# A change to a kernel

A Trainium2 kernel in Tile for eight cores. Each change is traced through the code before it is run; then its result is given, and at the end why.

## The inputs

From the reference program:

~~~python
D_MODEL = 1024
BATCH = 1
SEQ = 2048
DEPTH = 1
CHUNK = 64
POOL_WIDTH = D_MODEL // 2
N_POOL_GROUPS = 4
POOL_GROUP = POOL_WIDTH // N_POOL_GROUPS
POOL_WINDOWS = (2, 4, 8, 16)
CONV_WIDTH = D_MODEL // 2
CONV_K = 3
N_BRANCHES = 2
N_EXPERTS = 64
TOP_K = 8
EXPERT_HIDDEN = 256
SHARED_HIDDEN = 256
ROUTED_SCALE = 2.5
ROW_BLOCK = 128
EPS = 1e-6
IN_COLS = POOL_WIDTH + 3 * CONV_WIDTH + N_BRANCHES * D_MODEL
kernel_name = "hybrid_pool_shortconv_moe_block"
_drawn_inputs = setup_float32
def setup_float32(seed: int = 0) -> dict:
    key = jax.random.key(0)
    ks = jax.random.split(key, 24)
    f32 = jnp.float32
    nrm = lambda k, shape, fan_in: jax.random.normal(k, shape, f32) * (fan_in ** -0.5)
    d = D_MODEL
    return {
        "x": jax.random.normal(ks[0], (BATCH, SEQ, d), f32),
        "g_mix": 1.0 + 0.05 * jax.random.normal(ks[1], (d,), f32),
        "w_in": nrm(ks[2], (d, IN_COLS), d),
        "b_gate": 0.05 * jax.random.normal(ks[3], (N_BRANCHES * d,), f32),
        "w_pool_group": nrm(ks[4], (N_POOL_GROUPS, POOL_GROUP, POOL_GROUP), POOL_GROUP),
        "pool_scale": 1.0 + 0.1 * jax.random.normal(ks[5], (POOL_WIDTH,), f32),
        "w_pool_out": nrm(ks[6], (POOL_WIDTH, d), POOL_WIDTH),
        "conv_w": nrm(ks[7], (CONV_K, CONV_WIDTH), CONV_K),
        "w_conv_out": nrm(ks[8], (CONV_WIDTH, d), CONV_WIDTH),
        "w_o": nrm(ks[9], (d, d), d),
        "g_ffn": 1.0 + 0.05 * jax.random.normal(ks[10], (d,), f32),
        "w_router": nrm(ks[11], (d, N_EXPERTS), d),
        "router_bias": 0.01 * jax.random.normal(ks[12], (N_EXPERTS,), f32),
        "e_gate": nrm(ks[13], (N_EXPERTS, d, EXPERT_HIDDEN), d),
        "e_up": nrm(ks[14], (N_EXPERTS, d, EXPERT_HIDDEN), d),
        "e_down": nrm(ks[15], (N_EXPERTS, EXPERT_HIDDEN, d), EXPERT_HIDDEN),
        "s_gate": nrm(ks[16], (d, SHARED_HIDDEN), d),
        "s_up": nrm(ks[17], (d, SHARED_HIDDEN), d),
        "s_down": nrm(ks[18], (SHARED_HIDDEN, d), SHARED_HIDDEN),
        "g_final": 1.0 + 0.05 * jax.random.normal(ks[19], (d,), f32),
    }
def setup_float32(seed=0):
    import zlib
    import numpy as np
    out = dict(_drawn_inputs(seed))
    spreads = {}
    factors = {}
    for name, (base, spread) in spreads.items():
        noise = np.random.default_rng([zlib.crc32(name.encode()), seed]).standard_normal(out[name].shape)
        drawn = base * np.exp(spread * noise) if base else spread * noise
        out[name] = __import__('jax').numpy.asarray(drawn.astype(out[name].dtype))
    for name, factor in factors.items():
        out[name] = (out[name] * factor).astype(out[name].dtype)
    return out
def setup_inputs():
    return {k: jnp.asarray(v).astype(jnp.bfloat16) for k, v in setup_float32(0).items()}
~~~

## The kernel

This version passes the check below.

~~~python
import contextlib
import numpy as np
import concourse.bass as bass
import concourse.tile as tile
from concourse import mybir
from concourse.libnrt import PhysicalAddress, get_dma_mask_from_physical, logical_to_physical_core_id
from concourse.kernels.custom_comms.mesh import (
    tile_mesh_allgather_device,
    tile_mesh_alltoall_device,
    tile_mesh_einops_device,
)
F32 = mybir.dt.float32
F16 = mybir.dt.float16
BF16 = mybir.dt.bfloat16
I32 = mybir.dt.int32
U32 = mybir.dt.uint32
U16 = mybir.dt.uint16
ALU = mybir.AluOpType
ACTF = mybir.ActivationFunctionType
AXX = mybir.AxisListType.X
GROUPS = [list(range(8))]
EPS = 1e-6
TPC = 256
HALO = 16
NT = TPC + HALO
WINDOWS = (2, 4, 8, 16)
NE = 8
BASE = 1088
R1 = 1152
R2 = R1 + 1024
ROWS = R2 + 256
SLOTS = {1: 128, 2: 128, 3: 96, 4: 128}
P2 = 7
def input_shard_spec():
    allax = ("core_a", "core_b", "hbm")
    return {
        "e_gate": (allax, None, None),
        "e_up": (allax, None, None),
        "e_down": (allax, None, None),
    }
def _consts():
    p = np.arange(128)
    c = {}
    c["ident"] = np.eye(128, dtype=np.float16)
    c["repl"] = (p[None, :] % 16 == p[:, None] // 8).astype(np.float16)
    c["tri"] = (p[:, None] < p[None, :]).astype(np.float16)
    r8 = np.arange(8)
    tok = np.stack([r8[None, :] * 128 + p[:, None], R1 + r8[None, :] * 128 + p[:, None]], 1) - BASE
    c["tok"] = tok.reshape(128, 16).astype(np.float16)
    c["iotaA"] = np.broadcast_to(np.arange(32)[None, :, None], (128, 32, 8)).reshape(128, 256).astype(np.float16)
    ib = np.where(np.arange(8) < P2, np.arange(8), 500)
    c["iotaB"] = np.broadcast_to(ib[None, :, None], (128, 8, 8)).reshape(128, 64).astype(np.float16)
    f = np.zeros((128, 96), np.float32)
    f[:, 0:64] = (np.arange(64) % 8 != 0)[None, :]
    f[:, 64:72] = (np.arange(8)[None, :] == (p[:, None] // 32 + 4 * (p[:, None] // 16 % 2)))
    f[:, 72] = p - 64
    f[:, 73] = p + R2 - BASE
    f[:, 74] = p + R2 + 128 + 64
    f[:, 75] = p + R2 + 64
    f[:, 76] = p + 1024 + 64
    f[:, 80:88] = (np.arange(8)[None, :] == p[:, None] % 8)
    c["cf"] = f
    tab = np.zeros((8, 80), np.float32)
    for core in range(8):
        for gi, w in enumerate(WINDOWS):
            t = np.arange(16) + core * 256
            tab[core, gi * 16:gi * 16 + 16] = 1.0 / np.minimum(t + 1, w)
        tab[core, 64] = 1.0 if core > 0 else 0.0
    c["tab"] = tab
    return c
def kernel(tc, ins, outs, dbg=None):
    nc = tc.nc
    out = outs[0]
    cst = _consts()
    d_ident = nc.inline_tensor(cst["ident"], name="c_ident")
    d_tri = nc.inline_tensor(cst["tri"], name="c_tri")
    d_repl = nc.inline_tensor(cst["repl"], name="c_repl")
    d_tok = nc.inline_tensor(cst["tok"], name="c_tok")
    d_ia = nc.inline_tensor(cst["iotaA"], name="c_ia")
    d_ib = nc.inline_tensor(cst["iotaB"], name="c_ib")
    d_cf = nc.inline_tensor(cst["cf"], name="c_f")
    d_tab = nc.inline_tensor(cst["tab"], name="c_tab")
    acc = nc.dram_tensor("acc_rows", [ROWS, 1024], BF16)
    hrows = nc.dram_tensor("h_rows", [ROWS, 1024], F16)
    pid = nc.sync.partition_id()
    pid_act = nc.scalar.partition_id()
    def dump(name, ap):
        if dbg is not None:
            t = nc.dram_tensor("dbg_" + name, list(ap.shape), ap.dtype)
            nc.sync.dma_start(out=t[tuple(slice(None) for _ in ap.shape)], in_=ap)
    with (
        tc.tile_pool(name="w4", bufs=1) as wpool,
        tc.tile_pool(name="const", bufs=1) as cp,
        tc.tile_pool(name="keep", bufs=1) as kp,
        tc.tile_pool(name="psum", bufs=8, space=bass.MemoryType.PSUM) as pp,
        contextlib.ExitStack() as stk,
    ):
        lp = stk.enter_context(tc.tile_pool(name="lists", bufs=1))
        stk_a = stk.enter_context(contextlib.ExitStack())
        ap_ = stk_a.enter_context(tc.tile_pool(name="act", bufs=1))
        wk = stk_a.enter_context(tc.tile_pool(name="work", bufs=2))
        def w4():
            return wpool.tile([128, 2048], BF16, name="w4", tag="w4", bufs=24)
        def ps():
            return pp.tile([128, 512], F32, name="ps", tag="ps")
        xt = ap_.tile([128, 2, 1024], BF16, name="xt")
        xh = wk.tile([16, 1024], BF16, name="xh", tag="hlo", bufs=1)
        x2d = ins["x"].rearrange("b s d -> (b s) d")
        nc.sync.dma_start(out=xt[:], in_=x2d[bass.ds(pid * 256, 256), :].rearrange("(t p) d -> p t d", p=128))
        nc.sync.dma_start(out=xh[:], in_=x2d[bass.ds((pid * 256 + 2032) % 2048, 16), :])
        ident = cp.tile([128, 128], F16, name="ident")
        tri = cp.tile([128, 128], F16, name="tri")
        tok = cp.tile([128, 2, 8], F16, name="tok")
        iota_a = cp.tile([128, 32, 8], F16, name="iota_a")
        iota_b = cp.tile([128, 8, 8], F16, name="iota_b")
        cf = cp.tile([128, 96], F32, name="cf")
        tab = cp.tile([128, 80], F32, name="tab")
        repl = cp.tile([128, 128], F16, name="repl")
        vec_bf = cp.tile([128, 8], BF16, name="vec_bf")
        vrow = cp.tile([32, 128], BF16, name="vrow")
        vec = cp.tile([128, 48], F32, name="vec")
        nc.scalar.dma_start(out=ident[:], in_=d_ident[:, :])
        nc.scalar.dma_start(out=tab[:], in_=d_tab[bass.ds(pid_act, 1), :].to_broadcast([128, 80]))
        nc.scalar.dma_start(out=vec_bf[:], in_=ins["g_mix"].rearrange("(p k) -> p k", k=8))
        nc.gpsimd.dma_start(out=vrow[0:16, :], in_=ins["b_gate"].rearrange("(m p) -> m p", p=128))
        nc.gpsimd.dma_start(out=vrow[16:20, :], in_=ins["pool_scale"].rearrange("(m p) -> m p", p=128))
        nc.gpsimd.dma_start(out=vrow[20:32, :], in_=ins["conv_w"].rearrange("j (m p) -> (j m) p", p=128))
        nc.vector.tensor_copy(out=vec[:, 0:8], in_=vec_bf[:])
        pv_ = ps()
        nc.tensor.matmul(pv_[:, 0:32], lhsT=vrow[:], rhs=ident[0:32, 0:32], start=True, stop=True)
        nc.vector.tensor_copy(out=vec[:, 16:48], in_=pv_[:, 0:32])
        gm = lambda k: vec[:, k:k + 1]
        gmask = cp.tile([128, 8], F32, name="gmask")
        nc.vector.tensor_scalar(out=gmask[:], in0=vec[:, 0:8], scalar1=tab[:, 64:65], scalar2=None, op0=ALU.mult)
        win = ins["w_in"].rearrange("(p k) c -> p k c", k=8)
        w_in_t = {}
        chain = []
        def paced(ins_):
            if len(chain) >= 2:
                tc.add_manual_dep(ins_.ins, chain[-2].ins.name, mybir.DependencyInfo(mybir.DependencyClass.Sync, mybir.DependencyReason.DATA), reason="pace")
            chain.append(ins_)
        def load_win(ch):
            t = w4()
            nc.sync.dma_start(out=t[:].rearrange("p (k c) -> p k c", k=8), in_=win[:, :, ch * 256:(ch + 1) * 256])
            w_in_t[ch] = t
        order = [0, 4, 6, 5, 7, 1, 2, 3] + list(range(8, 16))
        wgrp = cp.tile([128, 4, 128], BF16, name="wgrp")
        for ch in order[:8]:
            load_win(ch)
            if ch == 0:
                nc.scalar.dma_start(out=wgrp[:], in_=ins["w_pool_group"].rearrange("g c d -> c g d"))
        wpo = [w4() for _ in range(2)]
        for i in range(2):
            nc.sync.dma_start(out=wpo[i][:].rearrange("p (k c) -> p k c", k=2),
                              in_=ins["w_pool_out"].rearrange("(k p) c -> p k c", p=128)[:, 2 * i:2 * i + 2, :])
        wco = [w4() for _ in range(2)]
        for i in range(2):
            nc.sync.dma_start(out=wco[i][:].rearrange("p (k c) -> p k c", k=2),
                              in_=ins["w_conv_out"].rearrange("(k p) c -> p k c", p=128)[:, 2 * i:2 * i + 2, :])
        for ch in order[8:]:
            load_win(ch)
        wo = [w4() for _ in range(4)]
        for i in range(4):
            nc.sync.dma_start(out=wo[i][:].rearrange("p (k c) -> p k c", k=2),
                              in_=ins["w_o"].rearrange("(k p) c -> p k c", p=128)[:, 2 * i:2 * i + 2, :])
        wr = cp.tile([128, 8, 64], BF16, name="wr")
        nc.sync.dma_start(out=wr[:], in_=ins["w_router"].rearrange("(p k) e -> p k e", k=8))
        rb = cp.tile([128, 64], BF16, name="rb")
        gffn = cp.tile([128, 1024], BF16, name="gffn")
        gfin = cp.tile([128, 1024], BF16, name="gfin")
        nc.sync.dma_start(out=gffn[:], in_=ins["g_ffn"].rearrange("(o d) -> o d", o=1).to_broadcast([128, 1024]))
        nc.sync.dma_start(out=rb[:], in_=ins["router_bias"].rearrange("(o e) -> o e", o=1).to_broadcast([128, 64]))
        nc.sync.dma_start(out=cf[:], in_=d_cf[:, :])
        nc.sync.dma_start(out=tri[:], in_=d_tri[:, :])
        nc.sync.dma_start(out=repl[:], in_=d_repl[:, :])
        nc.sync.dma_start(out=tok[:].rearrange("p t r -> p (t r)"), in_=d_tok[:, :])
        nc.sync.dma_start(out=iota_a[:].rearrange("p q e -> p (q e)"), in_=d_ia[:, :])
        nc.sync.dma_start(out=iota_b[:].rearrange("p q e -> p (q e)"), in_=d_ib[:, :])
        sg, su, sd = w4(), w4(), w4()
        nc.sync.dma_start(out=sg[:], in_=ins["s_gate"].rearrange("(p k) h -> p (k h)", k=8))
        nc.sync.dma_start(out=su[:], in_=ins["s_up"].rearrange("(p k) h -> p (k h)", k=8))
        nc.sync.dma_start(out=sd[:], in_=ins["s_down"].rearrange("(p k) h -> p (k h)", k=2))
        zero = lp.tile([128, 1024], BF16, name="zero")
        nc.gpsimd.memset(zero[:], 0.0)
        nc.sync.dma_start(out=hrows[1024:R1, :], in_=zero[:].bitcast(F16))
        for i in range(R2, ROWS, 128):
            nc.sync.dma_start(out=hrows[i:i + 128, :], in_=zero[:].bitcast(F16))
        ewg, ewu, ewd = [], [], []
        for e in range(NE):
            a, b_, d_ = w4(), w4(), w4()
            paced(nc.sync.dma_start(out=a[:], in_=ins["e_gate"][e].rearrange("(p k) h -> p (k h)", k=8)))
            paced(nc.sync.dma_start(out=b_[:], in_=ins["e_up"][e].rearrange("(p k) h -> p (k h)", k=8)))
            paced(nc.sync.dma_start(out=d_[:], in_=ins["e_down"][e].rearrange("(p k) h -> p (k h)", k=2)))
            ewg.append(a)
            ewu.append(b_)
            ewd.append(d_)
        for i in range(0, ROWS, 256):
            n = min(256, ROWS - i)
            paced(nc.sync.dma_start(out=acc[i:i + n, :].rearrange("(i p) d -> p i d", p=128), in_=zero[:].unsqueeze(1).to_broadcast([128, n // 128, 1024])))
        nc.sync.dma_start(out=gfin[:], in_=ins["g_final"].rearrange("(o d) -> o d", o=1).to_broadcast([128, 1024]))
        mhalf = cp.tile([128, 4], F32, name="mhalf")
        nc.gpsimd.memset(mhalf[:], -0.5)
        def rfac(dst, ss, n):
            nc.vector.tensor_scalar(out=dst, in0=ss, scalar1=1.0 / 1024, scalar2=EPS, op0=ALU.mult, op1=ALU.add)
            nc.gpsimd.tensor_tensor(out=dst, in0=dst, in1=mhalf[:, 0:n], op=ALU.pow)
        ss = cp.tile([128, 4], F32, name="ss")
        nc.vector.memset(ss[:], 1.0)
        warm = cp.tile([128, 1], F32, name="warm")
        nc.scalar.activation(out=warm[:], in_=mhalf[:, 0:1], func=ACTF.Sigmoid)
        junk = wk.tile([128, 1024], BF16, name="junk", tag="junk", bufs=1)
        junk2 = wk.tile([128, 1024], BF16, name="junk2", tag="h2l", bufs=1)
        nc.scalar.activation(out=junk[:], in_=xt[:, 0, :], func=ACTF.Square, accum_out=ss[:, 0:1])
        nc.vector.scalar_tensor_tensor(out=junk2[:], in0=xt[:, 1, :], scalar=1.0, in1=xt[:, 1, :], op0=ALU.mult, op1=ALU.mult, accum_out=ss[:, 1:2])
        nc.scalar.activation(out=junk[:16, :], in_=xh[:, :], func=ACTF.Square, accum_out=ss[:16, 2:3])
        rr = cp.tile([128, 4], F32, name="rr")
        rfac(rr[:, 0:3], ss[:, 0:3], 3)
        diag = cp.tile([128, 3, 128], F16, name="diag")
        for t in range(3):
            nc.vector.tensor_scalar(out=diag[:, t, :], in0=ident[:], scalar1=rr[:, t:t + 1], scalar2=None, op0=ALU.mult)
        hT = ap_.tile([128, 8, NT], F16, name="hT")
        for k in range(8):
            p = ps()
            nc.tensor.matmul(p[:, 0:16], lhsT=xh[:].rearrange("t (p k) -> t p k", k=8)[:, :, k], rhs=diag[0:16, 2, 0:16], start=True, stop=True)
            for t in range(2):
                nc.tensor.matmul(p[:, 16 + t * 128:144 + t * 128], lhsT=xt[:, t, :].rearrange("t (p k) -> t p k", k=8)[:, :, k],
                                 rhs=diag[:, t, :], start=True, stop=True)
            nc.vector.tensor_scalar(out=hT[:, k, 0:16], in0=p[:, 0:16], scalar1=gmask[:, k:k + 1], scalar2=None, op0=ALU.mult)
            if k % 2:
                nc.vector.tensor_scalar(out=hT[:, k, 16:NT], in0=p[:, 16:NT], scalar1=gm(k), scalar2=None, op0=ALU.mult)
            else:
                nc.scalar.activation(out=hT[:, k, 16:NT], in_=p[:, 16:NT], func=ACTF.Copy, scale=gm(k))
        dump("hT", hT[:])
        def proj(ct, halo):
            lo = 0 if halo else HALO
            w = w_in_t[ct // 2][:].rearrange("p (k c) -> p k c", k=8)
            p = ps()
            for k in range(8):
                nc.tensor.matmul(p[:, lo:NT], lhsT=w[:, k, (ct % 2) * 128:(ct % 2) * 128 + 128], rhs=hT[:, k, lo:NT],
                                 start=(k == 0), stop=(k == 7))
            return p
        mixed = ap_.tile([128, 4, TPC], F16, name="mixed")
        def pool_in(g):
            p = proj(g, True)
            u = wk.tile([128, NT], F32, name="u", tag="u", bufs=2)
            nc.scalar.copy(out=u[:], in_=p[:, 0:NT])
            prev = u
            for lv in range(g + 1):
                sh = 1 << lv
                cur = wk.tile([128, NT], F32, name="s", tag="s", bufs=2)
                valid = 2 * sh - 1
                nc.vector.tensor_tensor(out=cur[:, valid:NT], in0=prev[:, valid:NT], in1=prev[:, valid - sh:NT - sh], op=ALU.add)
                prev = cur
            po = wk.tile([128, TPC], F16, name="po", tag="po", bufs=4)
            first = wk.tile([128, 16], F32, name="first", tag="first", bufs=2)
            nc.vector.tensor_tensor(out=first[:], in0=prev[:, 16:32], in1=tab[:, g * 16:g * 16 + 16], op=ALU.mult)
            nc.vector.tensor_tensor(out=po[:, 0:16], in0=first[:], in1=u[:, 16:32], op=ALU.subtract)
            nc.vector.scalar_tensor_tensor(out=po[:, 16:TPC], in0=prev[:, 32:NT], scalar=1.0 / WINDOWS[g], in1=u[:, 32:NT],
                                           op0=ALU.mult, op1=ALU.subtract)
            return po
        def pool_mix(g, po):
            pm = ps()
            nc.tensor.matmul(pm[:, 0:TPC], lhsT=wgrp[:, g, :], rhs=po[:], start=True, stop=True)
            nc.scalar.activation(out=mixed[:, g, :], in_=pm[:, 0:TPC], func=ACTF.Copy, scale=vec[:, 32 + g:33 + g])
        conv = ap_.tile([128, 4, TPC], F16, name="conv")
        def conv_in(c):
            pg = proj(8 + c, True)
            gcs = wk.tile([128, NT], F32, name="gcs", tag="u", bufs=2)
            nc.scalar.copy(out=gcs[:], in_=pg[:, 0:NT])
            pv = proj(12 + c, True)
            cv = wk.tile([128, NT], F32, name="cv", tag="cv", bufs=2)
            nc.vector.tensor_tensor(out=cv[:], in0=pv[:, 0:NT], in1=gcs[:], op=ALU.mult)
            t1 = wk.tile([128, TPC], F32, name="t1", tag="t1", bufs=2)
            nc.vector.tensor_scalar(out=t1[:], in0=cv[:, 14:14 + TPC], scalar1=vec[:, 36 + c:37 + c], scalar2=None, op0=ALU.mult)
            t2 = wk.tile([128, TPC], F32, name="t2", tag="t1", bufs=2)
            nc.vector.scalar_tensor_tensor(out=t2[:], in0=cv[:, 15:15 + TPC], scalar=vec[:, 40 + c:41 + c], in1=t1[:], op0=ALU.mult, op1=ALU.add)
            t3 = wk.tile([128, TPC], F32, name="t3", tag="t3", bufs=4)
            nc.vector.scalar_tensor_tensor(out=t3[:], in0=cv[:, 16:16 + TPC], scalar=vec[:, 44 + c:45 + c], in1=t2[:], op0=ALU.mult, op1=ALU.add)
            return t3
        def conv_mix(c, t3):
            pb = proj(4 + c, False)
            nc.vector.tensor_tensor(out=conv[:, c, :], in0=pb[:, HALO:NT], in1=t3[:], op=ALU.mult)
        pos_ = [pool_in(g) for g in range(2)]
        t3s = [conv_in(0)]
        for g in range(2):
            pool_mix(g, pos_[g])
        t3s += [conv_in(c) for c in range(1, 4)]
        pos_ += [pool_in(g) for g in range(2, 4)]
        for c in range(4):
            conv_mix(c, t3s[c])
        for g in range(2, 4):
            pool_mix(g, pos_[g])
        dump("conv", conv[:])
        x1 = kp.tile([128, 2, 1024], F32, name="x1")
        hrow = ap_.tile([128, 2, 1024], F16, name="hrow")
        h2T = ap_.tile([128, 2, 8, 128], F16, name="h2T")
        wm16 = kp.tile([64, 2, 128], F16, name="wm16")
        ss2 = cp.tile([128, 2], F32, name="ss2")
        r2 = cp.tile([128, 2], F32, name="r2")
        def merge(t, out):
            mg = ap_.tile([128, 8, 128], F16, name="merged", tag="merged", bufs=2)
            out.append(mg)
            tl = HALO + t * 128
            for m in range(8):
                pgt, pbr = ps(), ps()
                gt = wk.tile([128, 2, 128], F32, name="gt", tag="gt", bufs=2)
                for br in range(2):
                    ct = 16 + br * 8 + m
                    w = w_in_t[ct // 2][:].rearrange("p (k c) -> p k c", k=8)
                    for k in range(8):
                        nc.tensor.matmul(pgt[:, br * 128:br * 128 + 128], lhsT=w[:, k, (ct % 2) * 128:(ct % 2) * 128 + 128],
                                         rhs=hT[:, k, tl:tl + 128], start=(k == 0), stop=(k == 7))
                for br in range(2):
                    nc.scalar.activation(out=gt[:, br, :], in_=pgt[:, br * 128:br * 128 + 128], func=ACTF.Sigmoid,
                                         bias=vec[:, 16 + br * 8 + m:17 + br * 8 + m])
                for br, (wsrc, act) in enumerate(((wpo, mixed), (wco, conv))):
                    for k in range(4):
                        nc.tensor.matmul(pbr[:, br * 128:br * 128 + 128],
                                         lhsT=wsrc[k // 2][:, (k % 2) * 1024 + m * 128:(k % 2) * 1024 + m * 128 + 128],
                                         rhs=act[:, k, t * 128:t * 128 + 128], start=(k == 0), stop=(k == 3))
                pr = wk.tile([128, 2, 128], F32, name="pr", tag="pr", bufs=2)
                nc.vector.tensor_tensor(out=pr[:].rearrange("p b t -> p (b t)"), in0=pbr[:, 0:256], in1=gt[:].rearrange("p b t -> p (b t)"), op=ALU.mult)
                nc.gpsimd.tensor_tensor(out=mg[:, m, :], in0=pr[:, 0, :], in1=pr[:, 1, :], op=ALU.add)
                yield
        def out_proj(t, mg):
            pn = [ps(), ps()]
            for ks in (range(7), range(7, 8)):
                for n in range(2):
                    for k in ks:
                        nc.tensor.matmul(pn[n][:], lhsT=mg[:, k, :], rhs=wo[k // 2][:, (k % 2) * 1024 + n * 512:(k % 2) * 1024 + n * 512 + 512],
                                         start=(k == 0), stop=(k == 7))
                yield
            for n in range(2):
                nc.vector.tensor_tensor(out=x1[:, t, n * 512:(n + 1) * 512], in0=pn[n][:], in1=xt[:, t, n * 512:(n + 1) * 512], op=ALU.add)
        def norm2(t):
            junk = wk.tile([128, 1024], BF16, name="junk", tag="junk", bufs=1)
            nc.scalar.activation(out=junk[:], in_=x1[:, t, :], func=ACTF.Square, accum_out=ss2[:, t:t + 1])
            rfac(r2[:, t:t + 1], ss2[:, t:t + 1], 1)
            h2f = wk.tile([128, 1024], F32, name="h2f", tag="h2f", bufs=1)
            hlo = wk.tile([128, 1024], F16, name="hlo", tag="hlo", bufs=1)
            h2l = wk.tile([128, 8, 128], F16, name="h2l", tag="h2l", bufs=1)
            nc.vector.scalar_tensor_tensor(out=h2f[:], in0=x1[:, t, :], scalar=r2[:, t:t + 1], in1=gffn[:], op0=ALU.mult, op1=ALU.mult)
            nc.scalar.copy(out=hrow[:, t, :], in_=h2f[:])
            nc.vector.tensor_tensor(out=hlo[:], in0=h2f[:], in1=hrow[:, t, :], op=ALU.subtract)
            yield
            for i, (src, dst) in enumerate(((hrow[:, t, :], h2T[:, t]), (hlo[:], h2l[:]))):
                pt = pp.tile([128, 1024], F16, name="pt", tag="ps")
                sv = src.rearrange("t (p k) -> t p k", k=8)
                for k in range(8):
                    nc.tensor.transpose(pt[:, k * 128:(k + 1) * 128], sv[:, :, k], ident[:])
                cpy = nc.vector.tensor_copy if i else nc.scalar.copy
                cpy(out=dst, in_=pt[:].rearrange("p (k t) -> p k t", k=8))
            yield
            pl = ps()
            i = 0
            for src in (h2T[:, t], h2l[:]):
                for k in range(8):
                    nc.tensor.matmul(pl[:, 0:64], lhsT=src[:, k, :], rhs=wr[:, k, :], start=(i == 0), stop=(i == 15))
                    i += 1
            sc = wk.tile([128, 64], F32, name="sc", tag="sc", bufs=2)
            nc.scalar.activation(out=sc[:], in_=pl[:, 0:64], func=ACTF.Sigmoid)
            sel = wk.tile([128, 64], F32, name="sel", tag="sel", bufs=1)
            nc.vector.tensor_tensor(out=sel[:], in0=sc[:], in1=rb[:], op=ALU.add)
            m8 = wk.tile([128, 8], F32, name="m8", tag="m8", bufs=2)
            nc.vector.max(out=m8[:], in_=sel[:])
            rp = wk.tile([128, 64], F32, name="rp", tag="rp", bufs=1)
            nc.vector.match_replace(out=rp[:], in_to_replace=m8[:], in_values=sel[:], imm_value=-1e30)
            nc.vector.tensor_tensor(out=rp[:], in0=rp[:], in1=sel[:], op=ALU.not_equal)
            wsel = wk.tile([128, 64], F32, name="wsel", tag="wsel", bufs=2)
            wsum = wk.tile([128, 1], F32, name="wsum", tag="wsum", bufs=2)
            nc.vector.scalar_tensor_tensor(out=wsel[:], in0=sc[:], scalar=1.0, in1=rp[:], op0=ALU.mult, op1=ALU.mult, accum_out=wsum[:])
            nc.vector.reciprocal(out=wsum[:], in_=wsum[:])
            w16 = lp.tile([128, 64], F16, name="w16", tag="w16", bufs=2)
            nc.vector.tensor_scalar(out=w16[:], in0=wsel[:], scalar1=wsum[:], scalar2=2.5, op0=ALU.mult, op1=ALU.mult)
            yield
            pt = pp.tile([128, 1024], F16, name="pt", tag="ps")
            nc.tensor.transpose(pt[0:64, 0:128], w16[:], ident[:])
            nc.vector.tensor_copy(out=wm16[:, t, :], in_=pt[0:64, 0:128])
        wall = lp.tile([8, 2, 8, 128], F16, name="wall")
        def send_w(t):
            tile_mesh_alltoall_device(tc, wall[:, t], wm16[:, t, :], "R (S e) t -> S e R t", replica_groups=GROUPS, stream="w%d" % t)
        def send_h(t):
            lo = t * R1
            tile_mesh_allgather_device(tc, hrows[lo:lo + 1024, :].rearrange("(r p) d -> r p d", r=8), hrow[:, t, :],
                                       "R p f -> S R p f", replica_groups=GROUPS, stream="h%d" % t)
        def ffn_hidden(pool, wg, wu, rhs_of_k, n, tag, by_sigmoid=False):
            pgate, pup = ps(), ps()
            for w, p in ((wg, pgate), (wu, pup)):
                wv = w[:].rearrange("p (k h two) -> p k h two", k=8, two=2)
                for mt in range(2):
                    for k in range(8):
                        nc.tensor.matmul(p[:, mt * n:(mt + 1) * n], lhsT=wv[:, k, :, mt], rhs=rhs_of_k(k), start=(k == 0), stop=(k == 7))
            sl = pool.tile([128, 2 * n], F32, name="sl", tag="sl" + tag, bufs=2)
            hid = pool.tile([128, 2, n], BF16, name="hid", tag="hid" + tag, bufs=2)
            if by_sigmoid:
                sg_ = pool.tile([128, 2 * n], F32, name="sg_", tag="sl" + tag, bufs=2)
                nc.scalar.activation(out=sg_[:], in_=pgate[:, 0:2 * n], func=ACTF.Sigmoid)
                nc.vector.tensor_tensor(out=sl[:], in0=pgate[:, 0:2 * n], in1=sg_[:], op=ALU.mult)
            else:
                nc.scalar.activation(out=sl[:], in_=pgate[:, 0:2 * n], func=ACTF.Silu)
            nc.vector.tensor_tensor(out=hid[:].rearrange("p m t -> p (m t)"), in0=pup[:, 0:2 * n], in1=sl[:], op=ALU.mult)
            return hid
        def shared_expert(t):
            hid = ffn_hidden(wk, sg, su, lambda k: h2T[:, t, k, :], 128, "s", by_sigmoid=True)
            yield
            for n in range(2):
                p = ps()
                for k in range(2):
                    nc.tensor.matmul(p[:], lhsT=hid[:, k, :], rhs=sd[:, k * 1024 + n * 512:k * 1024 + n * 512 + 512], start=(k == 0), stop=(k == 1))
                xs = x1[:, t, n * 512:(n + 1) * 512]
                nc.vector.tensor_tensor(out=xs, in0=p[:], in1=xs, op=ALU.add)
        ones = cp.tile([128, 128], F16, name="ones")
        nc.vector.memset(ones[:], 1.0)
        qh = lp.tile([128, 2, 64], F16, name="qh")
        colh = lp.tile([128, 2, 64], F16, name="colh")
        idw = lp.tile([128, 2, 2, 64], F16, name="idw")
        incl = lp.tile([128, 2, 64], F32, name="incl")
        over = lp.tile([128, 8], F32, name="over")
        need = lp.tile([128, 8], F32, name="need")
        skip = lp.tile([128, 8], F32, name="skip")
        most = lp.tile([128, 1], I32, name="most")
        A = [lp.tile([128, 8, 256], F16, name="A%d" % t) for t in range(2)]
        def positions(t):
            pt = pp.tile([128, 1024], F16, name="pt", tag="ps")
            for r in range(8):
                nc.tensor.transpose(pt[:, r * 8:(r + 1) * 8], wall[:, t, r, :], ident[0:8, 0:8])
            w_t = lp.tile([128, 64], F16, name="w_t", tag="w_t", bufs=2)
            nc.vector.tensor_copy(out=w_t[:].rearrange("p (e r) -> p e r", e=8), in_=pt[:, 0:64].rearrange("p (r e) -> p e r", e=8))
            nc.scalar.copy(out=idw[:, t, 1, :], in_=pt[:, 0:64])
            nc.scalar.copy(out=idw[:, t, 0, :].rearrange("p (r e) -> p r e", e=8), in_=tok[:, t, :].unsqueeze(2).to_broadcast([128, 8, 8]))
            msk = lp.tile([128, 64], F16, name="msk", tag="msk", bufs=2)
            nc.vector.tensor_scalar(out=msk[:], in0=w_t[:], scalar1=0.0, scalar2=None, op0=ALU.is_gt)
            yield
            ptri, pcnt = ps(), ps()
            nc.tensor.matmul(pcnt[:, 0:64], lhsT=ones[:], rhs=msk[:], start=True, stop=True)
            nc.tensor.matmul(ptri[:, 0:64], lhsT=tri[:], rhs=msk[:], start=True, stop=True)
            nc.vector.tensor_tensor_scan(out=incl[:, t, :], data0=cf[:, 0:64], data1=pcnt[:, 0:64], initial=0.0, op0=ALU.mult, op1=ALU.add)
            tot = incl[:, t, :].rearrange("p (e r) -> p e r", e=8)[:, :, 7]
            p1 = lp.tile([128, 64], F32, name="p1", tag="p1", bufs=2)
            p2 = lp.tile([128, 64], F32, name="p2", tag="p2", bufs=2)
            nc.vector.scalar_tensor_tensor(out=p1[:], in0=msk[:], scalar=-8192.0, in1=incl[:, t, :], op0=ALU.mult, op1=ALU.add)
            nc.vector.scalar_tensor_tensor(out=p2[:], in0=p1[:], scalar=8192.0, in1=pcnt[:, 0:64], op0=ALU.add, op1=ALU.subtract)
            if t == 0:
                nc.vector.tensor_scalar(out=over[:], in0=tot, scalar1=-128.0, scalar2=0.0, op0=ALU.add, op1=ALU.max)
                nc.vector.tensor_scalar(out=skip[:], in0=over[:], scalar1=128.0, scalar2=96.0, op0=ALU.is_gt, op1=ALU.mult)
                nc.vector.tensor_tensor(out=over[:], in0=over[:], in1=skip[:], op=ALU.add)
            else:
                nc.vector.tensor_tensor(out=p2[:].rearrange("p (e r) -> p e r", e=8), in0=p2[:].rearrange("p (e r) -> p e r", e=8),
                                        in1=over[:].unsqueeze(2).to_broadcast([128, 8, 8]), op=ALU.add)
                nc.vector.tensor_tensor(out=need[:], in0=over[:], in1=tot, op=ALU.add)
                nc.vector.tensor_reduce(out=most[:], in_=need[:], axis=AXX, op=ALU.max)
            posi = lp.tile([128, 64], I32, name="posi", tag="posi", bufs=2)
            nc.vector.tensor_tensor(out=posi[:], in0=p2[:], in1=ptri[:, 0:64], op=ALU.add)
            ci = lp.tile([128, 64], I32, name="ci", tag="ci", bufs=2)
            qi = lp.tile([128, 64], I32, name="qi", tag="qi", bufs=2)
            nc.vector.tensor_scalar(out=ci[:], in0=posi[:], scalar1=5, scalar2=None, op0=ALU.arith_shift_right)
            nc.vector.tensor_scalar(out=qi[:], in0=posi[:], scalar1=31, scalar2=None, op0=ALU.bitwise_and)
            for dst, src in ((colh, ci), (qh, qi)):
                nc.vector.tensor_copy(out=dst[:, t, :].rearrange("p (r e) -> p e r", e=8), in_=src[:].rearrange("p (e r) -> p e r", e=8))
            nc.vector.tensor_tensor(out=A[t][:].rearrange("p r (q e) -> p r q e", e=8),
                                    in0=qh[:, t, :].rearrange("p (r e) -> p r e", e=8).unsqueeze(2).to_broadcast([128, 8, 32, 8]),
                                    in1=iota_a[:].unsqueeze(1).to_broadcast([128, 8, 32, 8]), op=ALU.is_equal)
        def drop_cols(t, n):
            nc.vector.tensor_scalar(out=colh[:, t, :], in0=colh[:, t, :], scalar1=float(-n), scalar2=None, op0=ALU.add)
        def make_lists(pas, halves, out):
            nb = 2 if pas == 2 else 1
            ncol = 4 * nb
            if pas == 2:
                cskip = lp.tile([128, 64], F16, name="cskip", tag="ci", bufs=2)
                nc.vector.tensor_scalar(out=cskip[:], in0=colh[:, 0, :], scalar1=8.0, scalar2=3.0, op0=ALU.is_ge, op1=ALU.mult)
                nc.vector.scalar_tensor_tensor(out=colh[:, 0, :], in0=cskip[:], scalar=-4.0, in1=colh[:, 0, :], op0=ALU.add, op1=ALU.add)
            bbs = {}
            for t in halves:
                re = lambda ap: ap.rearrange("p (r e) -> p r e", e=8).unsqueeze(2).to_broadcast([128, 8, ncol, 8])
                m = lp.tile([128, 8, 8, 8], F16, name="m", tag="m", bufs=2)
                nc.vector.tensor_tensor(out=m[:, :, 0:ncol, :], in0=re(colh[:, t, :]),
                                        in1=iota_b[:, 0:ncol, :].unsqueeze(1).to_broadcast([128, 8, ncol, 8]), op=ALU.is_equal)
                bb = lp.tile([128, 8, 2, 64], F16, name="bb", tag="bb", bufs=2)
                for a in range(2):
                    nc.vector.tensor_tensor(out=bb[:, :, a, 0:ncol * 8].rearrange("p r (c e) -> p r c e", e=8), in0=m[:, :, 0:ncol, :],
                                            in1=re(idw[:, t, a, :]), op=ALU.mult)
                bbs[t] = bb
            yield
            W = ncol * 8
            pL = ps()
            pLv = pL[:, 0:4 * W].rearrange("p (h a w) -> p h a w", h=2, a=2)
            steps = [(t, r) for t in halves for r in range(8)]
            for h in range(2):
                for i, (t, r) in enumerate(steps):
                    nc.tensor.matmul(pLv[:, h], lhsT=A[t][:, r, h * 128:(h + 1) * 128], rhs=bbs[t][:, r, :, 0:W],
                                     start=(i == 0), stop=(i == len(steps) - 1))
            LM = lp.tile([128, 32, 8], F16, name="LM", tag="LM", bufs=2)
            nc.vector.tensor_tensor(out=LM[:, 0:W // 2, :], in0=pL[:, 0:4 * W].rearrange("p (x e) -> p x e", e=8),
                                    in1=cf[:, 80:88].unsqueeze(1).to_broadcast([128, W // 2, 8]), op=ALU.mult)
            yield
            pL2 = ps()
            nc.tensor.matmul(pL2[:, 0:4 * W], lhsT=repl[:], rhs=LM[:, 0:W // 2, :].rearrange("p x e -> p (x e)"), start=True, stop=True)
            S = lp.tile([128, 2, nb * 8, 8], F32, name="S", tag="S%d" % nb, bufs=1)
            for a in range(2):
                for b in range(nb):
                    src = pL2[:, 0:4 * W].rearrange("p (h a b j e) -> p a b e h j", h=2, a=2, b=nb, e=8)[:, a, b]
                    nc.vector.tensor_tensor(out=S[:, a, b * 8:(b + 1) * 8, :].rearrange("p e (h j) -> p e h j", h=2), in0=src,
                                            in1=cf[:, 64:72].rearrange("p (h j) -> p h j", h=2).unsqueeze(1).to_broadcast([128, 8, 2, 4]), op=ALU.mult)
            SR = lp.tile([128, 2, NE * nb], F32, name="SR", tag="SR%d" % nb, bufs=1)
            nc.vector.tensor_reduce(out=SR[:], in_=S[:], axis=AXX, op=ALU.add)
            e2 = lp.tile([128, NE * nb], F32, name="e2", tag="e2%d" % nb, bufs=1)
            g = 72 if pas == 1 else 73
            nc.vector.tensor_scalar(out=e2[:], in0=SR[:, 1], scalar1=0.0, scalar2=cf[:, g:g + 1], op0=ALU.is_equal, op1=ALU.mult)
            sidx = lp.tile([128, NE * nb], I32, name="sidx", tag="sidx%d" % nb, bufs=1)
            nc.vector.scalar_tensor_tensor(out=sidx[:], in0=SR[:, 0], scalar=float(BASE), in1=e2[:], op0=ALU.add, op1=ALU.add)
            ar = lp.tile([128, NE * nb], F32, name="ar", tag="p1", bufs=2)
            nc.vector.tensor_scalar(out=ar[:], in0=SR[:, 0], scalar1=0.0, scalar2=float(2 * R1), op0=ALU.is_lt, op1=ALU.mult)
            nc.vector.scalar_tensor_tensor(out=ar[:], in0=ar[:], scalar=-64.0, in1=SR[:, 0], op0=ALU.add, op1=ALU.add)
            e3 = lp.tile([128, NE * nb], F32, name="e3", tag="e2%d" % nb, bufs=1)
            for b in range(nb):
                bs = slice(b * 8, b * 8 + 8)
                g = 74 if pas == 1 else 75 + b
                nc.vector.tensor_scalar(out=e3[:, bs], in0=SR[:, 1, bs], scalar1=0.0, scalar2=cf[:, g:g + 1], op0=ALU.is_equal, op1=ALU.mult)
            aidx = lp.tile([128, NE * nb], I32, name="aidx", tag="aidx%d" % nb, bufs=1)
            nc.vector.tensor_tensor(out=aidx[:], in0=ar[:], in1=e3[:], op=ALU.add)
            out.append((sidx, SR, aidx))
        def tagged(pas, tag, bufs):
            return dict(tag=tag + "_o", bufs=1) if pas == 4 else dict(tag=tag, bufs=bufs)
        def slot(pas, e):
            return 8 + e if pas == 3 else e
        def gather(pas, e, lists):
            n, x = SLOTS[pas], slot(pas, e)
            xr = (mp if pas == 4 else lp).tile([128, 1024], F16, name="xr", **tagged(pas, "xr", 4))
            nc.gpsimd.indirect_dma_start(out=xr[0:n, :], out_offset=None, in_=hrows[0:R1 if pas == 1 else ROWS, :],
                                         in_offset=bass.IndirectOffsetOnAxis(ap=lists[0][0:n, x:x + 1].bitcast(U32), axis=0))
            return xr
        def turn(pas, xr):
            n = SLOTS[pas]
            xg = mp.tile([128, 8, n], F16, name="xg", **tagged(pas, "xg", 3))
            pt = pp.tile([128, 1024], F16, name="pt", tag="ps")
            sv = xr[0:n, :].rearrange("t (p k) -> t p k", k=8)
            for k in range(8):
                nc.tensor.transpose(pt[:, k * n:(k + 1) * n], sv[:, :, k], ident[0:n, 0:n])
            nc.vector.tensor_copy(out=xg[:], in_=pt[:, 0:8 * n].rearrange("p (k t) -> p k t", k=8))
            return xg
        def hidden(pas, wts, xg):
            return ffn_hidden(mp, wts[0], wts[1], lambda k: xg[:, k, :], SLOTS[pas], "m")
        def down(pas, e, wts, hid, lists):
            n, x = SLOTS[pas], slot(pas, e)
            first = scatter(1, y1[:, e, :], l1[0], e) if pas == 2 else None
            y = y1[:, e, :] if pas == 1 else mp.tile([128, 1024], BF16, name="y", **tagged(pas, "y", 3))
            wcol = lists[1][0:n, 1, x:x + 1]
            for c in range(2):
                p = ps()
                for k in range(2):
                    nc.tensor.matmul(p[0:n, :], lhsT=hid[:, k, 0:n], rhs=wts[2][:, k * 1024 + c * 512:k * 1024 + c * 512 + 512],
                                     start=(k == 0), stop=(k == 1))
                if c:
                    nc.scalar.activation(out=y[0:n, c * 512:(c + 1) * 512], in_=p[0:n, :], func=ACTF.Copy, scale=wcol)
                else:
                    nc.vector.tensor_scalar(out=y[0:n, c * 512:(c + 1) * 512], in0=p[0:n, :], scalar1=wcol, scalar2=None, op0=ALU.mult)
            if pas > 1:
                s = scatter(pas, y, lists, x)
                if first is not None:
                    tc.declare_no_dep(s.ins, first.ins, reason="the rows of one expert's slots are distinct")
        def scatter(pas, y, lists, x):
            n = SLOTS[pas]
            return nc.gpsimd.indirect_dma_start(
                out=acc[0:R1 if pas == 3 else ROWS, :],
                out_offset=bass.IndirectOffsetOnAxis(ap=lists[2][0:n, x:x + 1].bitcast(U32), axis=0),
                in_=y[0:n, :], in_offset=None, compute_op=ALU.add)
        def steps(*gens):
            for g in gens:
                yield from g
        def go(g, n=1):
            for _ in range(n):
                next(g, None)
        lists = {}
        l1, l2, mgs = [], [], []
        man = contextlib.ExitStack()
        man.enter_context(tc.manual_schedule(engines={mybir.EngineType.PE}))
        m0 = merge(0, mgs)
        m1 = merge(1, mgs)
        go(m0, 8)
        o0 = out_proj(0, mgs[0])
        go(o0, 3)
        c0 = norm2(0)
        go(c0)
        go(m1, 3)
        go(c0)
        send_h(0)
        go(m1, 2)
        go(c0)
        go(m1, 2)
        go(c0)
        send_w(0)
        go(m1, 1)
        o1 = out_proj(1, mgs[1])
        k0 = steps(positions(0), make_lists(1, [0], l1))
        go(o1, 1)
        go(k0)
        go(o1, 2)
        c1 = norm2(1)
        go(k0)
        go(c1)
        sh0 = shared_expert(0)
        go(sh0)
        go(k0)
        go(sh0)
        go(k0)
        go(c1)
        send_h(1)
        lists[1] = l1[0]
        xr_q = {0: gather(1, 0, l1[0]), 1: gather(1, 1, l1[0])}
        sh1 = shared_expert(1)
        go(sh1)
        go(c1)
        go(sh1)
        def late():
            go(c1)
            send_w(1)
            yield
            k1 = steps(positions(1), make_lists(2, [0, 1], l2))
            go(k1)
            yield
            go(k1)
            yield
            go(k1)
            yield
            go(k1)
            yield
        stk_a.close()
        mp = stk.enter_context(tc.tile_pool(name="moe", bufs=1, reuse_waits="tile"))
        lt = late()
        y1 = mp.tile([128, 8, 1024], BF16, name="y1", tag="big", bufs=2)
        wts = [(ewg[e], ewu[e], ewd[e]) for e in range(NE)]
        seq = [(q, e) for q in (1, 2, 3) for e in range(NE)]
        xg_q = {0: turn(1, xr_q[0])}
        man.close()
        ss3 = cp.tile([128, 2], F32, name="ss3")
        r3 = cp.tile([128, 2], F32, name="r3")
        ys = [mp.tile([128, 8, 1024], BF16, name="yall", tag="big", bufs=2) for t in range(2)]
        fins, oalls = {}, {}
        def collect(t):
            lo = R1 * (1 - t)
            tile_mesh_alltoall_device(tc, ys[t][:], acc[lo:lo + 1024, :].rearrange("(s p) d -> s p d", s=8),
                                      "R S p f -> S p R f", replica_groups=GROUPS, stream="y%d" % t)
        def total(t):
            for n in range(2):
                p = ps()
                for r in range(8):
                    nc.tensor.matmul(p[:], lhsT=ident[:], rhs=ys[t][:, r, n * 512:n * 512 + 512], start=(r == 0), stop=(r == 7))
                xs = x1[:, t, n * 512:(n + 1) * 512]
                nc.vector.tensor_tensor(out=xs, in0=p[:], in1=xs, op=ALU.add)
            junk = mp.tile([128, 1024], BF16, name="junk", tag="fin", bufs=2)
            nc.scalar.activation(out=junk[:], in_=x1[:, t, :], func=ACTF.Square, accum_out=ss3[:, t:t + 1])
            rfac(r3[:, t:t + 1], ss3[:, t:t + 1], 1)
            fins[t] = mp.tile([128, 1024], BF16, name="fin", tag="fin", bufs=2)
            nc.vector.scalar_tensor_tensor(out=fins[t][:], in0=x1[:, t, :], scalar=r3[:, t:t + 1], in1=gfin[:], op0=ALU.mult, op1=ALU.mult)
        def finish(t):
            oalls[t] = mp.tile([128, 8, 1024], BF16, name="oall", tag="big", bufs=2)
            with tc.collective(replica_groups=GROUPS, shared_outs=[oalls[t][:]], sems=1, stream="o%d" % t) as cc:
                (recv,) = cc.sems
                for arm in tc.SwitchCoreId([mybir.EngineType.Pool, mybir.EngineType.SP], n=128):
                    me = arm.logical % 8
                    chip = arm.logical - me
                    core = lambda r: logical_to_physical_core_id(chip + r, arm.node_id_4, trn_type="TRN2")
                    mask = lambda r: get_dma_mask_from_physical(core(r), core(0))
                    to = PhysicalAddress.from_phys(core(0), node_id=arm.node_id_4)
                    cc.remote_dma(oalls[t][:, me, :], fins[t][:], remote_sem=recv, pid=to.pnc, routing_id=to.rid, dma_engine_mask=mask(me))
                    if me == 0:
                        cc.wait_inc(recv, sum(bin(mask(r)).count("1") for r in range(8)), acquire=[oalls[t][:]])
                        nc.sync.dma_start(out=out[0].rearrange("(r t p) d -> p r t d", r=8, t=2)[:, :, t, :], in_=oalls[t][:])
        def overflow():
            top = nc.values_load(most[0:1, 0:1], min_val=0, max_val=2304)
            with tc.If(top > 32 * P2):
                for t in range(2):
                    drop_cols(t, P2)
                with tc.For_i(32 * P2, top, 128):
                    l4 = []
                    for _ in make_lists(4, [0, 1], l4):
                        pass
                    for e in range(NE):
                        xg = turn(4, gather(4, e, l4[0]))
                        down(4, e, wts[e], hidden(4, wts[e], xg), l4[0])
                    for t in range(2):
                        drop_cols(t, 4)
        both = {mybir.EngineType.PE, mybir.EngineType.Pool}
        man.enter_context(tc.manual_schedule(engines=both))
        for i, (pas, e) in enumerate(seq):
            if i + 2 < len(seq):
                p_, e_ = seq[i + 2]
                if p_ == 2 and 2 not in lists:
                    lists[2] = lists[3] = l2[0]
                xr_q[i + 2] = gather(p_, e_, lists[p_])
            hid = hidden(pas, wts[e], xg_q[i])
            if i + 1 < len(seq):
                xg_q[i + 1] = turn(seq[i + 1][0], xr_q[i + 1])
            go(lt)
            down(pas, e, wts[e], hid, lists[pas])
            if (pas, e) == (2, NE - 1):
                man.close()
                with tc.manual_schedule(engines={mybir.EngineType.PE}):
                    overflow()
                man.enter_context(tc.manual_schedule(engines=both))
            if (pas, e) == (3, 0):
                collect(0)
            if (pas, e) == (3, 5):
                total(0)
            if (pas, e) == (3, 6):
                man.close()
                finish(0)
                man.enter_context(tc.manual_schedule(engines=both))
        man.close()
        stk.enter_context(tc.manual_schedule(engines={mybir.EngineType.PE}))
        collect(1)
        total(1)
        finish(1)
~~~

## The check

Each version is built for the chip and then run in the instruction-level simulator with its race detector on. The run must end, and the outputs must be finite and agree with the reference within bounds. A version can fail by a data race, a semaphore race, a deadlock, NaN or inf, wrong values, a read of memory that it has not written, or a refusal by the build. The simulator fills memory that was never written with NaN and refuses most reads of bytes that still belong to an earlier tile. Tile gives a tile its slot at its first write; tiles of one tag take their slots in the order in which the code first writes them, while other ready work may be reordered; a deadlock over slots is found when the kernel is built.

## Change 1, to the kernel above

~~~diff
--- before.py
+++ after.py
@@ -500,12 +500,12 @@
                     src = pL2[:, 0:4 * W].rearrange("p (h a b j e) -> p a b e h j", h=2, a=2, b=nb, e=8)[:, a, b]
                     nc.vector.tensor_tensor(out=S[:, a, b * 8:(b + 1) * 8, :].rearrange("p e (h j) -> p e h j", h=2), in0=src,
                                             in1=cf[:, 64:72].rearrange("p (h j) -> p h j", h=2).unsqueeze(1).to_broadcast([128, 8, 2, 4]), op=ALU.mult)
-            SR = lp.tile([128, 2, NE * nb], F32, name="SR", tag="SR%d" % nb, bufs=1)
+            SR = (mp if pas == 4 else lp).tile([128, 2, NE * nb], F32, name="SR", tag="SR%d" % (0 if pas == 4 else nb), bufs=1)
             nc.vector.tensor_reduce(out=SR[:], in_=S[:], axis=AXX, op=ALU.add)
             e2 = lp.tile([128, NE * nb], F32, name="e2", tag="e2%d" % nb, bufs=1)
             g = 72 if pas == 1 else 73
             nc.vector.tensor_scalar(out=e2[:], in0=SR[:, 1], scalar1=0.0, scalar2=cf[:, g:g + 1], op0=ALU.is_equal, op1=ALU.mult)
-            sidx = lp.tile([128, NE * nb], I32, name="sidx", tag="sidx%d" % nb, bufs=1)
+            sidx = (mp if pas == 4 else lp).tile([128, NE * nb], I32, name="sidx", tag="sidx%d" % (0 if pas == 4 else nb), bufs=1)
             nc.vector.scalar_tensor_tensor(out=sidx[:], in0=SR[:, 0], scalar=float(BASE), in1=e2[:], op0=ALU.add, op1=ALU.add)
             ar = lp.tile([128, NE * nb], F32, name="ar", tag="p1", bufs=2)
             nc.vector.tensor_scalar(out=ar[:], in0=SR[:, 0], scalar1=0.0, scalar2=float(2 * R1), op0=ALU.is_lt, op1=ALU.mult)
@@ -515,7 +515,7 @@
                 bs = slice(b * 8, b * 8 + 8)
                 g = 74 if pas == 1 else 75 + b
                 nc.vector.tensor_scalar(out=e3[:, bs], in0=SR[:, 1, bs], scalar1=0.0, scalar2=cf[:, g:g + 1], op0=ALU.is_equal, op1=ALU.mult)
-            aidx = lp.tile([128, NE * nb], I32, name="aidx", tag="aidx%d" % nb, bufs=1)
+            aidx = (mp if pas == 4 else lp).tile([128, NE * nb], I32, name="aidx", tag="aidx%d" % (0 if pas == 4 else nb), bufs=1)
             nc.vector.tensor_tensor(out=aidx[:], in0=ar[:], in1=e3[:], op=ALU.add)
             out.append((sidx, SR, aidx))
         def tagged(pas, tag, bufs):
@@ -655,7 +655,7 @@
             oalls[t] = mp.tile([128, 8, 1024], BF16, name="oall", tag="big", bufs=2)
             with tc.collective(replica_groups=GROUPS, shared_outs=[oalls[t][:]], sems=1, stream="o%d" % t) as cc:
                 (recv,) = cc.sems
-                for arm in tc.SwitchCoreId([mybir.EngineType.Pool, mybir.EngineType.SP], n=128):
+                for arm in tc.SwitchCoreId([mybir.EngineType.Pool], n=128):
                     me = arm.logical % 8
                     chip = arm.logical - me
                     core = lambda r: logical_to_physical_core_id(chip + r, arm.node_id_4, trn_type="TRN2")
@@ -664,10 +664,12 @@
                     cc.remote_dma(oalls[t][:, me, :], fins[t][:], remote_sem=recv, pid=to.pnc, routing_id=to.rid, dma_engine_mask=mask(me))
                     if me == 0:
                         cc.wait_inc(recv, sum(bin(mask(r)).count("1") for r in range(8)), acquire=[oalls[t][:]])
-                        nc.sync.dma_start(out=out[0].rearrange("(r t p) d -> p r t d", r=8, t=2)[:, :, t, :], in_=oalls[t][:])
+            for arm in tc.SwitchCoreId([mybir.EngineType.SP], n=128):
+                if arm.logical % 8 == 0:
+                    nc.sync.dma_start(out=out[0].rearrange("(r t p) d -> p r t d", r=8, t=2)[:, :, t, :], in_=oalls[t][:])
         def overflow():
             top = nc.values_load(most[0:1, 0:1], min_val=0, max_val=2304)
-            with tc.If(top > 32 * P2):
+            with tc.If(top > 32 * P2, preferred_fallthrough_block=False):
                 for t in range(2):
                     drop_cols(t, P2)
                 with tc.For_i(32 * P2, top, 128):
@@ -681,25 +683,27 @@
                         drop_cols(t, 4)
         both = {mybir.EngineType.PE, mybir.EngineType.Pool}
         man.enter_context(tc.manual_schedule(engines=both))
+        ahead = 2
         for i, (pas, e) in enumerate(seq):
-            if i + 2 < len(seq):
-                p_, e_ = seq[i + 2]
+            while ahead < min(len(seq), i + (3 if i < NE + 2 else 4 if i < 2 * NE - 2 else 5)):
+                p_, e_ = seq[ahead]
                 if p_ == 2 and 2 not in lists:
                     lists[2] = lists[3] = l2[0]
-                xr_q[i + 2] = gather(p_, e_, lists[p_])
+                xr_q[ahead] = gather(p_, e_, lists[p_])
+                ahead += 1
+            if (pas, e) == (3, 0):
+                collect(0)
             hid = hidden(pas, wts[e], xg_q[i])
             if i + 1 < len(seq):
                 xg_q[i + 1] = turn(seq[i + 1][0], xr_q[i + 1])
             go(lt)
             down(pas, e, wts[e], hid, lists[pas])
-            if (pas, e) == (2, NE - 1):
+            if i == 5:
                 man.close()
                 with tc.manual_schedule(engines={mybir.EngineType.PE}):
                     overflow()
                 man.enter_context(tc.manual_schedule(engines=both))
-            if (pas, e) == (3, 0):
-                collect(0)
-            if (pas, e) == (3, 5):
+            if (pas, e) == (3, 4):
                 total(0)
             if (pas, e) == (3, 6):
                 man.close()
~~~

### Trace

1. The hunks in order.
   - `SR`, `sidx` and `aidx` of pass 4 move from `lp` (tags `SR1`, `sidx1`, `aidx1`) to `mp` (tags `SR0`, `sidx0`, `aidx0`).
   - `finish` uses one Pool-only switch inside the collective; the output DMA goes into an SP switch after it.
   - `tc.If` gains `preferred_fallthrough_block=False`.
   - The gather lookahead becomes 2, then 3, then 4 (`xr` tag, 4 slots).
   - `overflow()` moves from i=15 to i=5; `collect(0)` moves from after to before the compute of i=16; `total(0)` moves from i=21 to i=20.

2. Does pass 4 still share a slot with a live list? At i=5, `l1` is still needed: by `down` at i=6 and 7, and by `scatter(1, y1[:, e, :], l1[0], e)` during pass 2. In the old `lp` tags with bufs=1, a pass-4 list would have needed the slots of `l1`. The suffix `0 if pas == 4 else nb` separates them. Pass 4 still shares `S1`, `e21`, `p1`, `m`, `bb` and `LM`, but the earlier tiles there are scratch whose last read is inside `make_lists` itself. The consumers `gather`, `down` and `scatter` take the new tiles through `l4[0]`. Since `mp if pas == 4 else lp` evaluates `mp` only for pass 4, the pass-1 call made before `mp` exists does not touch the name. Closed.

3. Space, bytes per partition.
   - `w4` is 24·4096 = 98304; `const` 10208; `keep` 8704.
   - `lists`: zero 2048, wall 4096, A 8192, xr 8192, bb 4096, m 2048, LM 1024, the rest 7008; 36704 in all.
   - `moe`: big 32768, xg 6144, xg_o 2048, y 6144, y_o 2048, xr_o 2048, fin 4096, slm 2048, hidm 1024, so 58368; the new tags add 64+32+32, giving 58496.
   - Sum: 212416. The Trainium skill's SBUF page gives about 208 KiB usable, 212992. This leaves a few hundred bytes. The region before `stk_a.close()` is act 24832 plus work about 33920, or 58752, which is larger than `moe`, so the peak does not rise. Closed by the count.

4. Are the inputs of `overflow` produced before i=5? `late()` by iteration: i=0 `send_w(1)`; i=1 `positions(1)` to its yield; i=2 the rest of `positions(1)`, with `most` written by `tensor_reduce`, and `make_lists(2)` to its first yield; i=3 through `LM`; i=4 the end, where `out.append` fills `l2`. At i=5 `go(lt)` only exhausts the generator. So `most` exists, and pass 2's reads of `colh` precede `drop_cols`. The adjustment of `colh[:, 0]` with `cskip` is also already made, so `drop_cols(t, P2)` starts from the same columns as at i=15. `hrows` has both halves from `send_h(0)` and `send_h(1)`, and its padding rows are zeroed. Experts 6 and 7 are only waited for earlier; their loads have no dependency on pass 1 compute of later experts, because the shared weights and `wo` were consumed before the loop.

5. Does earlier accumulation change the sums? Pass 4 scatters into `acc[0:ROWS]` with `compute_op=ALU.add`. The DMA page of the Trainium skill warns that accumulating DMAs overlapping on the same bytes lose additions, so an ordering is required. The overlaps with the zero fill and with later pass-2 scatters are on the tracked tensor `acc`; the one waiver, `declare_no_dep(s.ins, first.ins, ...)`, names only the two scatters of one expert, whose rows are distinct. Pass 4 precedes `collect(0)` in the code still. Closed.

6. Lookahead. i=0: limit 3, gather 2. i=5: gather 7. i=6: gather 8, which is (2,0), and `l2[0]` exists since i=4. i=10: limit 14, gathers 12 and 13. i=14: limit 19, gathers 17 and 18. i=16: gather 20. i=19: gather 23, and then none. Slot test: gather i+4 at iteration i reuses the slot of xr_i, whose `turn` was issued at iteration i-1. Live tiles are i+1 to i+4, exactly 4. On the manual Pool order the gather waits for PE transposes that come earlier on PE, so no cycle forms. The turn of i+1 always finds its key in `xr_q`.

7. Can `collect(0)` precede `down(3,0)`? It reads `acc[1152:2176]`. Pass 3 writes `acc[0:R1]`, rows below 1152; its padding rows are 1024 to 1119. Half-0 tokens get row+1152 through `ar`, and pass 3 carries columns 4 to 6 from half 1 only, since `skip` and `cskip` keep half 0 out of them. The final writers of the collected rows are the scatters at i=15 or earlier, all ahead of the collective. Closed.

8. `total(0)` at i=20 reads `ys[0]`, issued at i=16. Every core issues that collect before its own total, and the Pool gathers have ended by i=19, so the PE wait has no circular partner. The tag `big` is first written in the order y1, ys0, oall0, ys1, oall1. Slot reuse: y1's last scatter is at i=15, ahead of oall0; ys1 follows `total(0)`; oall1 needs an earlier tile released, and none of these needs a later one.

9. The output DMA outside the collective: is the read still behind the arrivals? In arm 0 `cc.wait_inc(recv, ..., acquire=[oalls[t][:]])` stays in the Pool switch, and `oalls[t][:]` is a `shared_outs` of the collective. The SP read follows in the code as a reader of that tile, so the dependency from the collective and its switch orders it. The reuse by oall1 waits for that reader. Empty SP arms on cores 1 to 7 read nothing. The internals of the collective's exit are not printed.

10. The `If` keyword concerns block placement by its name; its implementation is not printed, and nothing in the body changes with it. Apart from pass 4's `SR`, `sidx` and `aidx`, operands and engines of all moved instructions are the same.

11. Forecast: no fault follows from the printed lines. The riskiest new access is the SP read of `oalls[t]` outside the collective, closed by `acquire=[oalls[t][:]]` together with `shared_outs`; next is the early overflow, closed by the separate `SR0`, `sidx0` and `aidx0` tags. A pass is expected.

Verdict before the run: it passes the check (chance of passing: 85 in 100).

### Result

The version passed the check.

## Why change 1 passed

A near version deadlocked:

~~~text
concourse.bass_interp.DeadlockException: Deadlock detected!
Tile SR_2088 (needed by I-2023, BassTileConditionalBlock from kernel.py::672) is waiting for a slot of tag 'SR1' of pool 'lists' (bufs=1); all of that tag's slots are held by SR_1373.
If the tiles on a line above must be live at the same time, raise bufs= for their tag or give some of them another tag.
Core 0, ins I-2632, InstMatmult from kernel.py::391 deadlocked waiting for instruction I-2615, InstMatmult from kernel.py::550 to start in instruction I-2632
Core 0, ins I-2633, InstMatmult from kernel.py::391 deadlocked waiting for instruction I-2632, InstMatmult from kernel.py::391 to start in instruction I-2633
[cut]
~~~

From that version to this one:

~~~diff
--- before.py
+++ after.py
@@ -501,10 +501,10 @@
                     nc.vector.tensor_tensor(out=S[:, a, b * 8:(b + 1) * 8, :].rearrange("p e (h j) -> p e h j", h=2), in0=src,
                                             in1=cf[:, 64:72].rearrange("p (h j) -> p h j", h=2).unsqueeze(1).to_broadcast([128, 8, 2, 4]), op=ALU.mult)
-            SR = lp.tile([128, 2, NE * nb], F32, name="SR", tag="SR%d" % nb, bufs=1)
+            SR = (mp if pas == 4 else lp).tile([128, 2, NE * nb], F32, name="SR", tag="SR%d" % (0 if pas == 4 else nb), bufs=1)
             nc.vector.tensor_reduce(out=SR[:], in_=S[:], axis=AXX, op=ALU.add)
             e2 = lp.tile([128, NE * nb], F32, name="e2", tag="e2%d" % nb, bufs=1)
             g = 72 if pas == 1 else 73
             nc.vector.tensor_scalar(out=e2[:], in0=SR[:, 1], scalar1=0.0, scalar2=cf[:, g:g + 1], op0=ALU.is_equal, op1=ALU.mult)
-            sidx = lp.tile([128, NE * nb], I32, name="sidx", tag="sidx%d" % nb, bufs=1)
+            sidx = (mp if pas == 4 else lp).tile([128, NE * nb], I32, name="sidx", tag="sidx%d" % (0 if pas == 4 else nb), bufs=1)
             nc.vector.scalar_tensor_tensor(out=sidx[:], in0=SR[:, 0], scalar=float(BASE), in1=e2[:], op0=ALU.add, op1=ALU.add)
             ar = lp.tile([128, NE * nb], F32, name="ar", tag="p1", bufs=2)
@@ -516,5 +516,5 @@
                 g = 74 if pas == 1 else 75 + b
                 nc.vector.tensor_scalar(out=e3[:, bs], in0=SR[:, 1, bs], scalar1=0.0, scalar2=cf[:, g:g + 1], op0=ALU.is_equal, op1=ALU.mult)
-            aidx = lp.tile([128, NE * nb], I32, name="aidx", tag="aidx%d" % nb, bufs=1)
+            aidx = (mp if pas == 4 else lp).tile([128, NE * nb], I32, name="aidx", tag="aidx%d" % (0 if pas == 4 else nb), bufs=1)
             nc.vector.tensor_tensor(out=aidx[:], in0=ar[:], in1=e3[:], op=ALU.add)
             out.append((sidx, SR, aidx))
~~~

The easiest place to break is moving `overflow()` to `i == 5`. `down(1, 6)` and `down(1, 7)` still read `wcol` from `l1`'s `SR`, and pass 2's `scatter(1, y1[:, e, :], l1[0], e)` still reads its `aidx`. Pass 4 has `nb = 1`, so under the old tags its lists would want the same bufs=1 slots.

The near version shows this. `SR_2088`, needed by the conditional block, waits for tag `SR1` of pool `lists`, held by `SR_1373`. Only passes 1 and 4 have `nb = 1`, so `SR_1373` is pass 1's `SR`. It is freed only after `down` for experts 6 and 7, whose matmuls are kept behind the block by the order of first writes in the PSUM tag `ps`, while the block waits for the slot. The message names the slot; this closing of the cycle is inferred.

The deciding rule comes from the code (bufs=1 per tag) and from the message: a tile waits until its tag's slot is free. The line `tag="SR%d" % (0 if pas == 4 else nb)`, with `sidx` and `aidx` likewise, gives pass 4 its own slots. Only `SR1` is in the printed message; `aidx1` would likely collide too, while `sidx1`'s last pass 1 gather is issued before the block.

In the earlier kernel the overflow came after `down(2, 7)`, when every read of `l1` was already issued.

On a chip. No chip run of this version is shown, and a pass in the simulator leaves that open.

The trace in hindsight. No step's conclusion is false. One detail of step 2 is: tag `p1` is also used by the `p1` tile of `positions`, whose last read is in `positions` and not in `make_lists`; that read too precedes the block. Step 2 decided it: `l1` is still live at i=5, and the suffix `0 if pas == 4 else nb` separates the lists. It did not say that sharing would deadlock; the near run supplies that. Step 3 recounts to 212416 bytes with `moe` at 58496, below the 58752 of act and work. Step 6's gathers recount too: 7 at i=5, 8 at i=6, 23 at i=19. Step 9 left the collective's exit as not printed; here `cc.wait_inc` announces a count and itself holds no engine, and a read of the acquired tile after the join of the switch waits for the largest count announced over the arms, which closes it. Step 10 read the `If` keyword by its name only; the pass settles it for this build in the simulator. Whether the overflow loop body runs on these inputs is not shown.

To carry over. When a conditional block is moved earlier under a manual engine order, check each bufs=1 tag its tiles use for an earlier tile whose last reader now comes after the block.
